# A change to a kernel

A Trainium2 kernel in raw Bass. Each change is traced through the code before it is run; then its result is given, and at the end why.

## The inputs

From the reference program:

~~~python
D_MODEL = 1024
BATCH = 1
SEQ = 2048
DEPTH = 1
DEC_BATCH = 8
DEC_SEQ = 1
PAST_LEN = 16384
PAGE_SIZE = 128
D_MIX = D_MODEL
W_A = D_MIX // 2
W_B = D_MIX - W_A
CHUNK = 128
H_A = 4
P_A = W_A // H_A
GROUP_B = 16
G_B = W_B // GROUP_B
N_STATE = 64
D_IN = 2 * W_A + W_B
N_EXPERTS = 16
N_EXPERT_GROUPS = 4
EXPERTS_PER_GROUP = N_EXPERTS // N_EXPERT_GROUPS
TOP_K = 2
D_FF_EXPERT = D_MODEL // 4
DEEPNORM_ALPHA = (2 * DEPTH) ** 0.25
DEEPNORM_BETA = (8 * DEPTH) ** -0.25
LN_EPS = 1e-5
DT_MIN = 1e-3
DT_MAX = 1e-1
kernel_name = "hymba_gmlp_s5_sharedrouter_moe_step"
~~~

The reference program's inputs, by name, type and shape:

~~~text
x_prompt: float32 [1, 2048, 1024]
x_sample: float32 [8, 1, 1024]
state_ssm_re: float32 [1, 8, 32, 64]
state_ssm_im: float32 [1, 8, 32, 64]
w_in: float32 [1, 1024, 1536]
w_out: float32 [1, 1024, 1024]
ln_v_g: float32 [1, 512]
ln_v_b: float32 [1, 512]
w_s: float32 [1, 4, 128, 128]
b_s: float32 [1, 4, 128]
ssm_a_re: float32 [1, 32, 64]
ssm_a_im: float32 [1, 32, 64]
ssm_log_dt: float32 [1, 32]
ssm_b_re: float32 [1, 32, 64, 16]
ssm_b_im: float32 [1, 32, 64, 16]
ssm_c_re: float32 [1, 32, 16, 64]
ssm_c_im: float32 [1, 32, 16, 64]
ssm_d: float32 [1, 32, 16]
w_glu: float32 [1, 32, 16, 16]
b_glu: float32 [1, 32, 16]
ln1_g: float32 [1, 1024]
ln1_b: float32 [1, 1024]
ln2_g: float32 [1, 1024]
ln2_b: float32 [1, 1024]
w_router: float32 [1024, 16]
router_bias: float32 [16]
w_gate: float32 [1, 16, 1024, 256]
w_up: float32 [1, 16, 1024, 256]
w_down: float32 [1, 16, 256, 1024]
~~~

## The kernel

This version passes the check below. Parts that the changes do not touch are left out, as marked.

~~~python
from contextlib import ExitStack, contextmanager
import concourse.bass as bass
from concourse import mybir
P = 128
F32 = mybir.dt.float32
I32 = mybir.dt.int32
F32R = mybir.dt.float32r
HIGH = -4096
PARTS = ((0, 0), (0, 1), (1, 0))
U32 = mybir.dt.uint32
ACT = mybir.ActivationFunctionType
ALU = mybir.AluOpType
AX = mybir.AxisListType.X
D = 1024
KD = D // P
SEQ = 2048
NS = 8
# ... lines 18 to 20 left out
G, Q, N = 32, 16, 64
# ... lines 22 to 25 left out
SUP = 512
NSUP = SEQ // SUP
KS = SUP // L
CH = SEQ // P
# ... lines 30 to 32 left out
ALPHA = 2.0 ** 0.25
# ... lines 34 to 37 left out
class Place:
    END = 229344
    def __init__(self, nc, at):
        self.nc, self.at = nc, at
    def __call__(self, name, shape, dt=F32):
        size = 4
        for n in shape[1:]:
            size *= n
        assert self.at + size <= self.END, f"{name} ends at {self.at + size}"
        tensor = self.nc.alloc_sbuf_tensor_at(name, shape, dt, offset=self.at)
        self.at += -(-size // 32) * 32
        return tensor
class Chain:
    def __init__(self, engine, sem):
        self.engine, self.sem, self.n, self.base = engine, sem, 0, None
# ... lines 53 to 64 left out
        self.before, self.per = self.n, per
        self.base, self.n = i * per + self.before, 0
    def leave(self, times):
        assert self.n == self.per, f"{self.n} steps an iteration, not {self.per}"
        self.base, self.n = None, self.before + times * self.per
def hybrid_step(nc, a, o):
    ctx = ExitStack()
    with ctx, nc.allow_non_contiguous_dma(reason="small parameters are laid out by state"):
        KB = 1024
        keep = Place(nc, 17408)
        def sb(name, shape, dt=F32, where=keep):
            return where(name, shape, dt)
# ... lines 77 to 80 left out
        def sems(names):
            return [phase_sem(n) for n in names.split()]
# ... lines 83 to 89 left out
        def dram(name, shape, dt=F32):
            return nc.dram_tensor(name, shape, dt).ap()
        u_dram = dram("u_blocks", [2, WA, HALF, K])
        us_dram = dram("u_sample", [WA, NS])
        sq_dram = dram("sq_mats", [PAIRS, P, 2, 4 * P])
        k_dram = dram("k_lags", [(L + HALF - 1) * Q, WA])
        XH = 2 * P
        NH = SEQ // XH
        xt_dram = [dram(f"x_turned_{n}", [NH, P, KD * (XH + NS)]) for n in ("high", "low")]
        XW = D + E
        x1_dram = dram("x1_rows", [SEQ + NS, XW])
# ... lines 101 to 107 stand in the diff
        ya_r = sb("ya_r", [P, CH, FT * P], F32R, where=Place(nc, ya_at))
        ya_u = sb("ya_u", [P, CH, FT * P], where=Place(nc, ya_at))
        early_at = keep.at
        p_re, p_im = sb("p_re", [P, L + 1, PAIRS]), sb("p_im", [P, L + 1, PAIRS])
# ... lines 112 to 115 left out
        cb_low, cb_high = (sb(f"cb_{n}", [P, PAIRS * 2 * Q], F32R, where=Place(nc, cb_at + i * PAIRS * 2 * Q * 4))
                           for i, n in enumerate(("low", "high")))
# ... lines 118 to 125 left out
        base = keep.at
# ... lines 127 to 159 left out
        with phase() as ph:
# ... lines 161 to 165 left out
            (id_zero, id_ready, w_v_in, xs_in, prm_in, b_in, c_in, d_in,
# ... lines 167 to 169 left out
             wv_high, wv_low, wv_low_dve) = sems("""id_zero id_ready w_v_in
# ... lines 171 to 190 left out
            wd_high, wd_low = sems("a_wd_high a_wd_low")
# ... lines 192 to 347 left out
            def _(act):
# ... lines 349 to 357 left out
                def w_high(f, ws=(0, 1)):
                    for w in ws:
                        act.wait_ge((w_xs_in, w_u_in)[w][f], 16)
                        nc.scalar.copy(w_hi[w][:, :, f * P:(f + 1) * P], w_raw[w][:, :, f * P:(f + 1) * P]).then_inc(w_hi_set, 1)
                def u_tile(i, f):
# ... lines 363 to 369 left out
                    for j, s, m in units_at(i * FT + f, 1):
                        act.wait_ge(wd_ld[s], m * 16 + 16)
                        nc.scalar.copy(wd_part(s, 1, True), wd_part(s, 0, False)).then_inc(wd_high, 1)
# ... lines 373 to 415 left out
            def _(dve):
                v = nc.vector
                ch = Chain(dve, dch)
                T = [tm[:, k, :] for k in range(16)]
                def low(c):
# ... lines 421 to 544 left out
                zr, zi = (x.unsqueeze(2).broadcast_to(sh) for x in (T[12], T[14]))
# ... lines 546 to 1046 left out
        with phase() as ph:
# ... lines 1048 to 1063 left out
            ts = sb("ts", [P, 4, PAIRS, NS], where=pt)
# ... lines 1065 to 1068 left out
            fin = sb("fin", [P, 2, PAIRS], where=pt)
# ... lines 1070 to 1161 left out
            def _(act):
# ... lines 1163 to 1173 left out
                for p in range(PAIRS):
# ... lines 1175 to 1177 left out
                    if p % 2 == 0:
                        act.wait_ge(wd_ld[p // 2 % CS], p // 4 * 16 + 16)
                        nc.scalar.copy(wd_hi[p // 2 % CS][:], wd_raw[p // 2 % CS][:]).then_inc(wd_high, 1)
# ... lines 1181 to 1186 left out
                def gate(n):
# ... lines 1188 to 1190 left out
                    nc.scalar.activation(sg[:, n % SG, :], pgl[n % 3], ACT.Sigmoid, bias=bglu[:, n // 4:n // 4 + 1]).then_inc(glu_sig, 1)
                def round_pieces(ns):
                    act.wait_ge(wg_ld, GUNITS * 16)
                    for n in ns:
                        nc.scalar.copy(wg_hi[n][:], wg_raw[n][:]).then_inc(wg_high, 1)
# ... lines 1196 to 1198 left out
                nc.scalar.copy(yts[:, 0], pst[1][:, 0, 0:FT * NS].rearrange("p (f s) -> p f s", s=NS)).then_inc(ys_copied, 1)
# ... lines 1200 to 1202 left out
                for f in range(FT):
                    nc.scalar.activation(yts[:, 1, f, :], pst[1][:, 0, 64 + f * NS:64 + (f + 1) * NS], ACT.Sigmoid,
                                         bias=bglu[:, f:f + 1]).then_inc(gs_sig, 1)
# ... lines 1206 to 1214 left out
                for k in range(WO_C):
                    nc.scalar.copy(wo[0][:, k, :], w_out[:, k, :]).then_inc(wo_high, 1)
                    gate(14 + k)
            @block.vector
            def _(dve):
# ... lines 1220 to 1234 left out
                def last_state(pair):
                    dve.wait_ge(h_set, 2 * pair + 2)
                    v.tensor_copy(fin[:, :, pair:pair + 1], hst[:, pair % 2, :, K:K + 1]).then_inc(fin_set, 1)
# ... lines 1238 to 1244 left out
                def carried_products():
                    dve.wait_ge(h0_turned, 1)
                    for k, (x, y) in enumerate([(lam_re, was_re), (lam_im, was_im), (lam_re, was_im), (lam_im, was_re)]):
                        v.tensor_tensor(ts[:, k], x, y, ALU.mult).then_inc(h0_set, 1)
# ... lines 1249 to 1287 left out
                v.tensor_tensor(h0[:, 0], ts[:, 0], bus[:, 0], ALU.add).then_inc(hs_set, 1)
                v.tensor_tensor(h0[:, 1], ts[:, 2], bus[:, 1], ALU.add).then_inc(hs_set, 1)
# ... lines 1290 to 1310 left out
                def out_low(k):
                    dve.wait_ge(wo_high, k + 1)
                    v.tensor_tensor(wo[1][:, k, :], w_out[:, k, :], wo[0][:, k, :].bitcast(F32), ALU.subtract).then_inc(wo_low, 1)
# ... lines 1314 to 1323 left out
            def _(pe):
# ... lines 1325 to 1349 left out
                def carried_states(pair):
# ... lines 1351 to 1353 left out
                    for r in range(2):
                        for g in range(2):
                            rows = slice(g * N, (g + 1) * N)
# ... lines 1357 to 1444 left out
        TILES = CH + 1
        BIG = 1e30
        ROWS = SEQ + NS
        NT = (2 * ROWS + E * (P - 1)) // P
        GS = 4
# ... lines 1450 to 1455 stand in the diff
        i48, i128 = sb("i48", [P, NT], where=steady), sb("i128", [P, P], where=steady)
        id1, xslot = sb("id1", [P, TILES], where=steady), sb("xslot", [1, NT], where=steady)
        padrow, ones_e = sb("padrow", [P, NT], where=steady), sb("ones_e", [P, E], where=steady)
        below = sb("below", [P, P], F32R, where=steady)
        late_ones = Place(nc, base - P * 4 - 32)
        ones2, less = sb("ones2", [P, P], F32R, where=late_ones), sb("less", [2, 1], where=late_ones)
        assert late_ones.at <= base
        CHOICES = {6: (0, 4), 10: (4, 4), 13: (8, 3)}
        LAST = sum(n for _, n in CHOICES.values())
        comb = sb("comb", [P, TILES, E], where=steady)
        cum = sb("cum", [P, LAST + 1, E], F32R, where=steady)
        ones_f = sb("ones_f", [P, P], where=Place(nc, late.at))
        assert steady.at <= mixs_at + 2 * WA * 4
        def out_stage(ph):
            pt = Place(nc, base)
            z = sb("z", [P, 2, D], where=pt)
            x1 = sb("x1", [P, 2, D], where=pt)
            ax1 = sb("ax1", [P, 2, D], where=pt)
            x1t = sb("x1t", [P, 2, KD, P], where=pt)
            assert pt.at == base + 32 * KB
            pt = Place(nc, base + 128 * KB)
            mixt = [sb(f"mixt_{n}", [P, 2, KD, P], F32R, where=pt) for n in ("high", "low")]
            g1_row, b1_row = sb("g1_row", [P, D], where=pt), sb("b1_row", [P, D], where=pt)
            st = sb("st1", [P, 2, 2, 6], where=pt)
            spare = sb("spare_d", [P, 1], where=pt)
# ... lines 1481 to 1486 stand in the diff
            oh1, oh2 = oh12[:, 0], oh12[:, 1]
            msk = sb("msk", [P, TILES + 1, E], F32R, where=kept)
            gate_k = sb("gate_k", [P, 2, TILES], where=kept)
            assert kept.at <= k_lag_at + 2 * WA * 4
# ... lines 1491 to 1498 left out
            part_k = sb("part_k", [P, 2, SEL, E], where=Place(nc, early_at))
            assert 2 * SEL * E * 4 <= cb_at - early_at
            RG = P // 4
            w_r = sb("w_r", [P, KD, RG], where=tmp_s)
            late_d = Place(nc, late.at + P * 4)
            rq, fold = sb("rq", [P, P], where=late_d), sb("fold", [P, E], where=late_d)
            assert tmp_s.at <= base - P * 4 - 32
            po = [[ph.enter_context(nc.psum_tensor(f"p_out{i}{n}", [P, SUP], F32)) for n in range(2)] for i in range(2)]
            pt_xx = ph.enter_context(nc.psum_tensor("p_x1t", [P, 2, 4, P], F32))
            ptr = [pt_xx[:, h] for h in range(2)]
            p_ls = ph.enter_context(nc.psum_tensor("p_router", [P, NT], F32))
            prt = p_ls[:, 0:E]
# ... lines 1511 to 1519 stand in the diff
            wd_high, wd_low = sems("d_wd_high d_wd_low")
            FIRST_D = AUNITS + BUNITS + CUNITS + GUNITS
            STEPS_D, used, left = {}, {}, NUNITS - FIRST_D
# ... lines 1523 to 1527 left out
            assert left == 0, left
# ... lines 1529 to 1536 left out
            ax1_stored = [phase_sem(f"ax1_stored{i}") for i in range(2)]
            comb_stored = phase_sem("comb_stored")
            def combine(gp, ch, lo, n):
                at = slice(lo, lo + n)
# ... lines 1541 to 1545 left out
            QW = D // 4
            def mixer(p):
                return (y[:, bass.ds(p - 1, 1)].rearrange("p o f n -> p (o f) n") for y in (ya, yb))
            def out_sync(sp, early):
                sp.wait_ge(out_stored, 64)
                sp.dma_start(z[0:NS, 0, :], a["x_sample"][:, 0, :]).then_inc(z_in[0], 16)
# ... lines 1552 to 1557 stand in the diff
                    sp.dma_start(z[:, b, :], a["x_prompt"][0, bass.ds(p * P + P, P), :]).then_inc(z_in[b], 16)
                def stores(p, b):
                    rows = bass.ds(p * P - P, P)
# ... lines 1561 to 1576 stand in the diff
                        sp.wait_ge(wd_st[p % 2], landed(p - 4, 2, 32))
                    for u, t in STEPS_D[p]:
                        sp.dma_start(raw_of(t), wd_src[u // 4, :, u % 4]).then_inc(wd_ld[p % 2], 16)
                def units_out(p):
                    sp.wait_ge(wd_low, landed(p, 1, 1))
                    for u, t in STEPS_D[p]:
                        for h in range(2):
                            sp.dma_start(wd_dram[h][u // 4, :, u % 4 * SUP:(u % 4 + 1) * SUP],
                                         (high_of, low_of)[h](t).bitcast(F32)).then_inc(wd_st[p % 2], 16)
                for p in range(2, CH + 1):
                    if p == CH:
                        sp.wait_ge(o_prod, CH + 1)
# ... lines 1589 to 1596 left out
                        units_out(p - 2)
                    if p - 2 in CHOICES:
                        lo, n = CHOICES[p - 2]
                        sp.wait_ge(comb_set, list(CHOICES).index(p - 2) + 1)
# ... lines 1601 to 1606 stand in the diff
                for s in (x1_stored, ax1_stored):
                    sp.wait_ge(s[0], (CH // 2 + 1) * 16)
                sp.wait_ge(x1_stored[1], CH // 2 * 16)
                sp.wait_ge(ax1_stored[1], (CH // 2 + 2) * 16)
            def out_gpsimd(gp):
                def low(c, b, n=P):
                    for h, src in enumerate(mixer(c)):
                        part = slice(h * FT, (h + 1) * FT)
                        gp.wait_ge(mix_high, c * 2 + h + 1)
                        gp.tensor_tensor(mixt[1][:, b, part, 0:n], src, mixt[0][:, b, part, 0:n].bitcast(F32),
                                         ALU.subtract).then_inc(mix_low, 1)
# ... lines 1618 to 1623 stand in the diff
                for g in range(1, 4):
                    part = ident[:, 0:E] if g == 1 else fold[:]
                    gp.tensor_tensor(fold[:], part, ident[:, g * RG:g * RG + E], ALU.add).then_inc(fold_set, 1)
                    gp.wait_ge(fold_set, g + 1)
                gp.memset(scores[:], 1.0).then_inc(sc_zero, 1)
                gp.memset(live[:], 1.0).then_inc(sc_zero, 1)
                gp.wait_ge(sc_zero, 2)
                gp.affine_select(out=live[:], in_=live[:], compare_op=ALU.is_ge, fill=0.0, base=NS - 1,
                                 pattern=[[0, 1]], channel_multiplier=-1).then_inc(sel_set, 1)
                io = dict(allow_small_or_imprecise_dtypes=True)
                gp.dma_start(rb[:], bass.AP(tensor=a["router_bias"].tensor, offset=0, ap=[[0, P], [1, E]])).then_inc(rb_in, 16)
                gp.iota(w4[:], [[-1, EG]], base=EG, channel_multiplier=0, **io).then_inc(sel_set, 1)
                gp.iota(w16_[:], [[-1, E]], base=E, channel_multiplier=0, **io).then_inc(sel_set, 1)
                for part in (oh1, oh2, gate_k):
                    gp.memset(part[:], 0.0).then_inc(sel_set, 1)
                gp.wait_ge(sel_set, 6)
                gp.tensor_copy(msk[:, 0:TILES], oh1[:]).then_inc(sel_set, 1)
                gp.tensor_copy(msk[:, TILES:], oh1[:, 0:1]).then_inc(sel_set, 1)
                gp.tensor_copy(cum[:, 0:1], oh1[:, 0:1]).then_inc(sel_set, 1)
                gp.memset(neg_half[:], -0.5).then_inc(half_set, 1)
                gp.wait_ge(half_set, 1)
# ... lines 1645 to 1648 left out
                gp.iota(i48[:], [[1, NT]], base=0, channel_multiplier=0, **io).then_inc(consts, 1)
                gp.iota(i128[:], [[2, P]], base=1 - P, channel_multiplier=0, **io).then_inc(consts, 1)
                gp.iota(id1[:], [[P, TILES]], base=1, channel_multiplier=1, **io).then_inc(consts, 1)
                gp.iota(padrow[:], [[0, NT // 2], [P, 2]], base=ROWS + 1, channel_multiplier=1, **io).then_inc(consts, 1)
                gp.iota(xslot[:], [[0, NT // GS], [XW, GS]], base=D, channel_multiplier=0, **io).then_inc(consts, 1)
                gp.memset(ones_f[:], 1.0).then_inc(consts, 1)
                gp.memset(ones_e[:], 1.0).then_inc(consts, 1)
                gp.iota(less[:], [[0, 1]], base=0, channel_multiplier=-1, **io).then_inc(consts, 1)
                gp.wait_ge(consts, 8)
                gp.tensor_copy(ones2[:], ones_f[:]).then_inc(consts, 1)
                gp.wait_ge(consts, 9)
                gp.affine_select(out=ones_f[:], in_=ones_f[:], compare_op=ALU.is_gt, fill=0.0, base=0,
                                 pattern=[[1, P]], channel_multiplier=-1).then_inc(consts, 1)
                gp.wait_ge(consts, 10)
                gp.tensor_copy(below[:], ones_f[:]).then_inc(consts, 1)
                ch = Chain(gp, dgch)
                gp.wait_ge(sel_set, 9)
                def count(step):
                    lo, n = CHOICES[step]
                    gp.wait_ge(chosen, list(CHOICES).index(step) + 1)
                    combine(gp, ch, lo, n).then_inc(comb_set, 1)
# ... lines 1670 to 1676 left out
                low(CH, 0)
# ... lines 1678 to 1680 left out
                gp.sem_inc(cum_set, 1)
                root(CH, 0)
            def out_scalar(act):
                def high(c, b, first=False, n=P):
                    if not first:
                        act.wait_ge(o_prod, c - 1)
                    for h, src in enumerate(mixer(c)):
                        nc.scalar.copy(mixt[0][:, b, h * FT:(h + 1) * FT, 0:n], src).then_inc(mix_high, 1)
                def tile(c, b, half, n=P):
# ... lines 1690 to 1696 stand in the diff
                        act.wait_ge(rq_prod, c - 1)
                    nc.scalar.copy(x1t[:, b, 0:4, 0:n], ptr[0][:, :, 0:n]).then_inc(x1t_act, 1)
                    if c == CH - 1:
                        nc.scalar.copy(x1t[:, b, 4:8, 0:n], ptr[1][:, :, 0:n]).then_inc(x1t_dve, 1)
                def parts(p, n=P):
                    act.wait_ge(rq_prod, p + 1)
                    if p:
                        act.wait_ge(r_prod, p)
                    nc.scalar.copy(rq[:, 0:n], prq[:, 0:n]).then_inc(rq_set, 1)
                def score(p, n=P):
                    act.wait_ge(r_prod, p + 1)
                    tile_row = CH if isinstance(p, int) and p == 0 else p - 1
                    nc.scalar.activation(scores[0:n, tile_row, :], prt[0:n, :], ACT.Sigmoid).then_inc(r_set, 1)
                def w_high(ks):
                    for k in ks:
                        nc.scalar.copy(wo[0][:, k, :], w_out[:, k, :]).then_inc(wo_high, 1)
                act.wait_ge(out_stored, 64)
                act.sem_inc(mix_high, 2)
# ... lines 1715 to 1724 left out
                act.wait_ge(sc_zero, 1)
                score(0, NS)
                def units(p):
# ... lines 1728 to 1730 left out
                    for u, t in STEPS_D[p]:
                        nc.scalar.copy(high_of(t), raw_of(t)).then_inc(wd_high, 1)
# ... lines 1733 to 1746 left out
            def out_vector(dve):
                v = nc.vector
                ch = Chain(dve, ddch)
                def select(lo, n, have, sample=False, rows=P):
                    dve.wait_ge(r_set, have)
                    tt, ts, stt, rd = v.tensor_tensor, v.tensor_scalar, v.scalar_tensor_tensor, v.tensor_reduce
# ... lines 1753 to 1791 left out
                    if not sample:
                        gates()
                        ch(tt(ms, o1, o2, ALU.add))
                        dve.sem_inc(chosen, 1)
# ... lines 1796 to 1801 left out
                    dve.sem_inc(chosen, 1)
                    gates()
                    ch.settle()
                    dve.sem_inc(gates_set, 1)
                def residual(c, b, half, n=P, halves=(0, 1)):
                    dve.wait_ge(z_in[b], (half + 1) * 16)
                    if 1 in halves:
                        dve.wait_ge(o_prod, c + 1)
                    else:
                        dve.wait_ge(o_half, 1)
                    for m in halves:
                        cols = slice(m * SUP, (m + 1) * SUP)
                        v.scalar_tensor_tensor(z[0:n, b, cols], z[0:n, b, cols], ALPHA, po[b][m][0:n, :], ALU.mult,
                                               ALU.add).then_inc(z_set, 1)
                def sums(c, b, n=P, halves=(0, 1)):
                    dve.wait_ge(z_set, c * 2 + 1 + halves[-1])
                    for m in halves:
                        ch.mark(v.bn_stats(st[0:n, b, m, :], z[0:n, b, m * SUP:(m + 1) * SUP]))
                def norm(c, b, first, half, n=P, summed=False):
# ... lines 1821 to 1826 left out
                    if not first:
                        dve.wait_ge(x1_stored[b], half * 16)
                        dve.wait_ge(ax1_set, c - 1)
# ... lines 1830 to 1834 left out
                def turn(c, b, first=False, n=P):
                    dve.wait_ge(x1_turned, c + 1)
                    if not first:
                        dve.wait_ge(rq_prod, c - 1)
                    v.tensor_copy(x1t[:, b, 4:8, 0:n], ptr[1][:, :, 0:n]).then_inc(x1t_dve, 1)
                for k in range(WO_C, KD):
                    dve.wait_ge(wo_high, k + 1 - WO_C)
                    dve.wait_ge(raw_read, k + 1 - WO_C)
                    v.tensor_tensor(wo[1][:, k, :], w_out[:, k, :], wo[0][:, k, :].bitcast(F32), ALU.subtract).then_inc(wo_low, 1)
# ... lines 1844 to 1851 left out
                dve.wait_ge(o_prod, 1)
                for g in range(4):
# ... lines 1854 to 1856 left out
                    if g % 2:
                        mm.then_inc(z_set, 1)
# ... lines 1859 to 1863 left out
                for c in range(2, CH):
# ... lines 1865 to 1868 left out
                    if c == 4:
                        dve.wait_ge(sel_set, 9)
                        dve.wait_ge(rb_in, 16)
                        dve.wait_ge(consts, 11)
# ... lines 1873 to 1881 left out
            def out_tensor(pe):
                t = nc.tensor
                def out(c, b, first, n=P, halves=(0, 1)):
                    pe.wait_ge(mix_low, c * 2 + 2)
                    if not first:
                        pe.wait_ge(z_set, c * 2 - 2)
# ... lines 1888 to 1892 left out
                    mm.then_inc(o_prod if 1 in halves else o_half, 1)
                def turn(c, b, first, n=P):
                    pe.wait_ge(x1_set, c + 1)
                    if not first:
                        pe.wait_ge(x1t_act, c)
                        pe.wait_ge(x1t_dve, c)
# ... lines 1899 to 1901 left out
                def route(c, b, first, n=P):
                    pe.wait_ge(x1t_act, c + 1)
                    pe.wait_ge(x1t_dve, c + 1)
                    if not first:
                        pe.wait_ge(rq_set, c)
# ... lines 1907 to 1909 left out
                    mm.then_inc(rq_prod, 1)
                def gather_parts(c, first, n=P):
                    pe.wait_ge(rq_set, c + 1)
                    if not first:
                        pe.wait_ge(r_set, c)
                    t.matmul(prt[0:n, :], rq[:, 0:n], fold[:], start=True, stop=True).then_inc(r_prod, 1)
# ... lines 1916 to 1920 left out
                for k in range(WO_C, KD):
                    sample_block(k, w_out, k == WO_C, False).then_inc(raw_read, 1)
# ... lines 1923 to 1925 left out
                mm.then_inc(o_prod, 1)
                pe.wait_ge(mix_low, 4)
                for k in range(KD):
                    if k >= WO_C:
                        pe.wait_ge(wo_low, k + 1 - WO_C)
# ... lines 1931 to 1934 left out
                mm.then_inc(o_prod, 1)
                turn(0, 0, True, NS)
                out(2, 0, False)
                pe.wait_ge(wr_in, 16)
                pe.wait_ge(fold_set, 4)
# ... lines 1940 to 1959 left out
                pe.wait_ge(z_set, CH * 2)
# ... lines 1961 to 1967 left out
        with phase() as ph:
# ... lines 1969 to 1979 left out
            hot = sb("hot", [P, 2, TILES, NT], F32R, where=Place(nc, base + 53 * KB))
            ROW_PARTS = ((0, 9), (9, TILES))
            warm = tmp("warm", [P, 1])
            assert pt.at <= base + 2 * D * 4, pt.at - base
            rowhot = sb("rowhot", [P, 2, TILES, P], F32R, where=Place(nc, base + 35 * KB))
            g_idx, s_idx = sb("g_idx", [P, NT], U32, where=late), sb("s_idx", [P, NT], U32, where=late)
# ... lines 1986 to 1988 left out
            assert small.at <= base + 53 * KB
            tab_e = sb("tab_e", [P, E], I32, where=late)
            spare, nothing = sb("spare_e", [P, 1], where=late), sb("nothing", [P, 1], where=late)
# ... lines 1992 to 2012 stand in the diff
            wd = [sb(f"wd_{n}", [P, 2, KD * FF], F32R, where=rows) for n in ("high", "low")]
            assert rows.at <= ya_at + 32 * KB
            pt = Place(nc, base + 53 * KB)
            wgu = sb("wgu", [P, 2, 2, GU], F32R, where=pt)
            junk = sb("junk", [P, D], where=Place(nc, base + 43 * KB))
# ... lines 2018 to 2035 stand in the diff
            (nothing_set, cnt_prod, tables_set, hot_set, list_prod, lists_set, raw_ready, wd_ready, hi_set, prep_done,
             edch, gi_set, si_set, x_turned, xt_hi, xt_lo, gu_prod, silu_set, h_set, h_turned, ht_set, d_prod, yo_act,
             yo_dve, te_set, row2_in, half_set, var_set, rstd_set, g_set, centred, scaled, shifted, y_stored,
             tile_set, tile_turned, diag_set, lift_prod, lifted, b_split, mean_set, ssq_set, fdch, spun, ht_high, low_set, lst_set, row_set, rowf_set, hot_ids, comb_set, comb_in, egch) = sems("""nothing_set cnt_prod tables_set2 hot_set list_prod
             lists_set raw_ready wd_ready w_high_set prep_done edch gi_set si_set xg_turned xg_act xg_dve gu_prod silu_set hh_set h_turned
             ht_set d_prod yo_act yo_dve te_set row2_in half2_set var2_set rstd2_set g_set centred scaled shifted
             y_stored tile_set tile_turned diag_set lift_prod lifted b_split mean_set ssq_set fdch spun ht_high w_low_set lst_set row_set rowf_set hot_ids comb_set2 comb_in egch""")
            acc_in = [phase_sem(f"acc_in{c}") for c in range(TILES)]
            gu_in = [phase_sem(f"gu_in{i}") for i in range(2)]
            wd_in = [phase_sem(f"wd_in{i}") for i in range(2)]
# ... lines 2046 to 2052 stand in the diff
            def shifts(n):
                return sum(k in "NS" for k in KINDS[:n + 1])
            def lifts(n):
                return sum(k in "PQ" for k in KINDS[:n + 1])
            def by_act(n):
                return sum(k in "SQ" for k in KINDS[:n + 1])
            def lift_rows(m):
                return [x[:, :] for x in pd] if m % 2 else [x.rearrange("p m f -> p (m f)") for x in pg]
            PAIRED = [(n, ORDER[n:n + 2]) for n in range(0, TILES, 2)]
            def tokens(c):
                return NS if c == CH else P
# ... lines 2064 to 2066 left out
            def _(sp):
# ... lines 2068 to 2094 left out
                sp.wait_ge(comb_set, 1)
                sp.dma_start(x1_dram[LAST * P:SEQ, D:].rearrange("(t p) e -> p t e", p=P), comb[:, LAST:CH, :]).then_inc(comb_in, 16)
                sp.dma_start(x1_dram[SEQ:, D:], comb[0:NS, CH, :]).then_inc(comb_in, 16)
# ... lines 2098 to 2110 left out
                        raw_landed(e + 1)
                    sp.wait_ge(d_prod, free)
                    down(e)
                    down_landed(e)
# ... lines 2115 to 2121 stand in the diff
                    sp.wait_ge(added[n], real[n])
                rows_in([c for c in ORDER if c < EARLY or c == CH])
                sp.wait_ge(prep_done, NT)
                sp.wait_ge(x_turned, NT)
                sp.wait_ge(h_set, NT - 2)
                for dst, name in ((g2_row, "ln2_g"), (b_both, "ln2_b"), (b2_row, "ln2_b")):
                    sp.dma_start(dst[:], bass.AP(tensor=a[name].tensor, offset=0, ap=[[0, dst.shape[0]], [1, D]])).then_inc(row2_in, 16)
                rows_in([c for c in ORDER if EARLY <= c < CH])
                for n, c in enumerate(ORDER):
                    if KINDS[n] in "PQ":
# ... lines 2132 to 2134 left out
                    if c == CH:
                        sp.dma_start(o["y_sample"][:, 0, :], row_of(c)).then_inc(y_stored, 16)
                    else:
                        sp.dma_start(o["y_prompt"][0, c * P:(c + 1) * P, :], row_of(c)).then_inc(y_stored, 16)
                sp.wait_ge(y_stored, TILES * 16)
            @block.gpsimd
            def _(gp):
                out_gpsimd(gp)
                gp.wait_ge(chosen, len(CHOICES) + 1)
# ... lines 2144 to 2157 left out
                def add(i, b, first):
# ... lines 2159 to 2164 left out
                    gp.wait_ge(yo_act, i + 1)
                    gp.wait_ge(yo_dve, i + 1)
                    gp.tensor_tensor(spare[:], nothing[:], nothing[:], ALU.add)
                    gp.indirect_dma_start(acc_dram, bass.IndirectOffsetOnAxis(ap=si[:, b:b + 1], axis=0),
                                          yo[:, b, :], None, compute_op=ALU.add).then_inc(added[b], 16)
                gp.wait_ge(gates_set, 1)
                combine(gp, Chain(gp, egch), LAST, TILES - LAST).then_inc(comb_set, 1)
# ... lines 2172 to 2186 left out
                def shift(n):
                    r, row = tokens(ORDER[n]), row_of(ORDER[n])
                    gp.wait_ge(scaled, shifts(n))
                    gp.tensor_tensor(row, row, b2_row[0:r, :], ALU.add).then_inc(shifted, 1)
# ... lines 2191 to 2195 left out
                gp.memset(half2[:], -0.5).then_inc(half_set, 1)
                gp.wait_ge(half_set, 1)
# ... lines 2198 to 2216 left out
            def _(dve):
# ... lines 2218 to 2221 left out
                dve.wait_ge(ax1_set, CH + 1)
                tt, ts, stt, rd = v.tensor_tensor, v.tensor_scalar, v.scalar_tensor_tensor, v.tensor_reduce
# ... lines 2224 to 2245 left out
                for lo, hi in ROW_PARTS:
                    for k in range(2):
                        sh = [P, hi - lo, P]
                        tt(rowhot[:, k, lo:hi], i128[:].unsqueeze(1).broadcast_to(sh),
                           rowf[:, k, lo:hi].unsqueeze(2).broadcast_to(sh), ALU.is_equal).then_inc(row_set, 1)
# ... lines 2251 to 2254 left out
                ts(tab_e[:], te[:], 1.0, None, ALU.add).then_inc(te_set, 1)
                def prep(i, slot, cs):
                    for c in cs:
                        at = slice(c * QG, (c + 1) * QG)
                        dve.wait_ge(hi_set, i * 4 + 4 + c + 1)
                        low = tt(wgu[:, slot, 1, at], raw[:, slot, at], wgu[:, slot, 0, at].bitcast(F32), ALU.subtract)
                        low.then_inc(prep_done if c == 3 else low_set, 1)
                prep(-1, 1, range(2))
                dve.wait_ge(list_prod, 1)
                ts(g_idx[:], p_ls[:, :], -1.0, 0.0, ALU.add, ALU.max).then_inc(lists_set, 1)
                ts(lst[:], p_ls[:, :], -1.0, None, ALU.add).then_inc(lst_set, 1)
# ... lines 2266 to 2274 left out
                ts(tab[0:1, 4, :], tix[:], 2.0, float(E), ALU.add, ALU.min).then_inc(te_set, 1)
                def turn(i, b):
                    for h in range(2):
                        part = slice(h * 4, h * 4 + 4)
                        dve.wait_ge(xt_hi, i * 2 + h + 1)
                        low = tt(xl[:, b, part, :], pt_x[h], xh[:, b, part, :].bitcast(F32), ALU.subtract)
                    low.then_inc(xt_lo, 1)
# ... lines 2282 to 2287 left out
                def tail(i, b, first):
                    dve.wait_ge(ht_high, i + 1)
                    tt(ht[1][:, b], pt_h[:, :, :], ht[0][:, b].bitcast(F32), ALU.subtract).then_inc(ht_set, 1)
                def result(i, b, first):
# ... lines 2292 to 2298 stand in the diff
                    at = dve.value_load(tab[0:1, 5, bass.ds(i, 1)], min_val=D, max_val=GS * XW - 1)
                    if not last:
                        prep(i, slot, range(1))
                    if begun:
# ... lines 2303 to 2336 left out
                    step(NT - 2 + b, b, last=b == 1)
                result(NT - 2, 0, False)
                tail(NT - 1, 1, False)
                dve.wait_ge(b_split, 1)
# ... lines 2341 to 2346 stand in the diff
                    if n in AHEAD:
                        dve.wait_ge(ssq_set, by_act(n))
                        ts(var2[0:r, n:n + 1], ssq2[0:r, n:n + 1], 1.0 / D, EPS, ALU.mult, ALU.add).then_inc(var_set, 1)
                        return
                    dve.wait_ge(acc_in[c], 16)
                    for m in range(2):
                        fin.mark(v.bn_stats(st2[0:r, n, m, :], row[:, m * SUP:(m + 1) * SUP]))
                    fin.settle()
                    v.memset(spare2[:], 0.0)
                    fin(v.bn_aggr(ag2[0:r, n, :], st2[0:r, n]))
                    ts(var2[0:r, n:n + 1], ag2[0:r, n, 1:2], EPS, None, ALU.add).then_inc(var_set, 1)
                def centre(n):
                    c = ORDER[n]
                    r, row = tokens(c), row_of(c)
                    g = pt_xx[0:r].rearrange("p h k n -> p (h k n)")
                    if n in AHEAD:
# ... lines 2363 to 2373 stand in the diff
            def _(act):
                def turn_b(i, b):
                    act.wait_ge(x_turned, i + 1)
                    for h in range(2):
                        nc.scalar.copy(xh[:, b, h * 4:h * 4 + 4, :], pt_x[h]).then_inc(xt_hi, 1)
                def high(slot):
                    for c in range(4):
                        at = slice(c * QG, (c + 1) * QG)
                        nc.scalar.copy(wgu[:, slot, 0, at], raw[:, slot, at]).then_inc(hi_set, 1)
                def quarter(i, slot, c):
# ... lines 2384 to 2388 left out
                    nc.scalar.copy(wgu[:, slot, 0, at], raw[:, slot, at]).then_inc(hi_set, 1)
# ... lines 2390 to 2398 left out
                def hidden_high(i, b, first):
# ... lines 2400 to 2402 left out
                    nc.scalar.copy(ht[0][:, b], pt_h[:, :, :]).then_inc(ht_high, 1)
# ... lines 2404 to 2421 left out
                    nc.scalar.activation(sl[:, b, :], pg[b][:, 0, :], ACT.Silu).then_inc(silu_set, 1)
                    if not last and (begun or b):
                        turn_b(i + 1, 1 - b)
                def result(i, b, first):
# ... lines 2426 to 2432 stand in the diff
                act.wait_ge(hot_set, 2)
                for c in range(TILES):
                    nc.scalar.mul(hot[:, :, c, :], hot[:, :, c, :].bitcast(F32), id1[:, c:c + 1]).then_inc(hot_ids, 1)
                nc.scalar.activation(warm[:], id1[:, 0:1], ACT.Silu)
# ... lines 2437 to 2449 left out
                act.wait_ge(row2_in, 48)
                nc.scalar.copy(b_high[:], b_both[:]).then_inc(b_split, 1)
                for h in range(2):
# ... lines 2453 to 2468 stand in the diff
                    act.wait_ge(centred, n + 1)
                    nc.scalar.mul(row, row, rstd2[0:r, n:n + 1]).then_inc(scaled, 1)
                def lift(n):
                    m, row = lifts(n), row_of(ORDER[n])
# ... lines 2473 to 2479 stand in the diff
                        if m not in LIFTED:
                            scale(m)
# ... lines 2482 to 2488 stand in the diff
                    if m in LIFTED:
                        lift(m)
            @block.tensor
            def _(pe):
# ... lines 2493 to 2500 left out
                pe.wait_ge(chosen, len(CHOICES) + 1)
                pe.wait_ge(cum_set, 1)
# ... lines 2503 to 2554 left out
                def down(i, b, first):
# ... lines 2556 to 2559 left out
                    if not first:
                        pe.wait_ge(yo_act, i)
                        pe.wait_ge(yo_dve, i)
# ... lines 2563 to 2593 left out
                pe.wait_ge(yo_act, NT)
                pe.wait_ge(yo_dve, NT)
# ... lines 2596 to 2622 left out
~~~

## The check

Each version is built for the chip and then run in the instruction-level simulator with its race detector on. The run must end, and the outputs must be finite and agree with the reference within bounds. A version can fail by a data race, a semaphore race, a deadlock, NaN or inf, wrong values, a read of memory that it has not written, or a refusal by the build. The simulator fills memory that was never written with NaN and refuses most reads of bytes that still belong to an earlier tile. The race detector takes semaphore waits and drains, with what follows from them, as order. Queue order serves between TensorE's matmuls and transposes, except in the row-tile case below; on another engine it does not order a compute instruction's write after an earlier compute instruction's read, whatever the distance. It also counts as data races, when nothing orders them, two engines on one PSUM bank and 32-partition quadrant, reads included; two matmuls from different row tiles of one tiling mode into one bank and quadrant; and two Pool instructions in which different Q7 cores both read or both write the same 16 partitions, the cores being counted from each operand's start partition. A wait on an engine's compute instruction covers its earlier compute instructions. Most reads of SBUF or PSUM bytes last written under another tensor's name are refused, padding included.

## Change 1, to the kernel above

~~~diff
--- before.py
+++ after.py
@@ -101,7 +101,8 @@
         wd_dram = [dram(f"w_down_{n}", [E, P, 4 * SUP]) for n in ("high", "low")]
         wd_src = a["w_down"][0].rearrange("e (p k) (h f) -> e p (k h) f", p=P, h=2)
         NUNITS = 4 * E
-        acc_dram = dram("acc_rows", [SEQ + NS + 2 * P, D])
+        AW = D + 2
+        acc_dram = dram("acc_rows", [SEQ + NS + 2 * P, AW])
         ident = sb("ident", [P, P])
         ya_at = keep.at
         ya = sb("ya", [P, CH, FT, P])
@@ -1450,6 +1451,7 @@
         NT += -NT % GS
         late = Place(nc, base + 153 * KB)
         scores = sb("scores", [P, TILES, E], where=late)
+        sum1 = sb("sum1", [P, TILES], where=late)
         GU = 2 * KD * FF
         QG = GU // 4
         steady = Place(nc, mixs_at)
@@ -1481,6 +1483,7 @@
             ag = sb("ag1", [P, 2, 2], where=pt)
             rs = sb("rs1", [P, 2, 2], where=pt)
             neg_half = sb("neg_half", [P, 1], where=pt)
+            zeros = sb("zeros", [P, CH + 2, 2], where=pt)
             assert pt.at <= base + 153 * KB, pt.at - base
             kept = Place(nc, k_lag_at)
             oh12 = sb("oh12", [P, 2, TILES, E], where=kept)
@@ -1511,9 +1514,9 @@
             pt_h = ph.enter_context(nc.psum_tensor("p_parts", [P, 2, P], F32))
             prq = pt_h[:, 0]
             (row_in, wr_in, half_set, mix_high, mix_low, o_prod, z_set, var_set, rstd_set, x1_set, ax1_set, x1_turned, x1t_act,
-             x1t_dve, r_prod, r_set, sc_zero, ddch, rb_in, sel_set, consts, wo_high, wo_low, rq_prod, rq_set, fold_set, chosen, comb_set, dgch, o_half, raw_read, cum_set, gates_set) = sems("""row1_in wr_in half_set mix_high mix_low o_prod z_set var1_set
+             x1t_dve, r_prod, r_set, sc_zero, ddch, rb_in, sel_set, consts, wo_high, wo_low, rq_prod, rq_set, fold_set, chosen, comb_set, dgch, o_half, raw_read, cum_set, gates_set, zeros_set, sums_zero) = sems("""row1_in wr_in half_set mix_high mix_low o_prod z_set var1_set
              rstd1_set x1_set ax1_set x1_turned x1t_act x1t_dve r_prod r_set sc_zero ddch
-             rb_in sel_set consts wo_high wo_low rq_prod rq_set fold_set chosen comb_set dgch o_half raw_read cum_set gates_set""")
+             rb_in sel_set consts wo_high wo_low rq_prod rq_set fold_set chosen comb_set dgch o_half raw_read cum_set gates_set zeros_set sums_zero""")
             z_in = [phase_sem(f"z_in{i}") for i in range(2)]
             x1_stored = [phase_sem(f"x1_stored{i}") for i in range(2)]
             wd_ld, wd_st = ([phase_sem(f"d_wd_{k}{i}") for i in range(2)] for k in ("in", "stored"))
@@ -1552,6 +1555,9 @@
                 sp.dma_start(z[:, 1, :], a["x_prompt"][0, 0:P, :]).then_inc(z_in[1], 16)
                 for dst, name in ((g1_row, "ln1_g"), (b1_row, "ln1_b")):
                     sp.dma_start(dst[:], bass.AP(tensor=a[name].tensor, offset=0, ap=[[0, P], [1, D]])).then_inc(row_in, 16)
+                sp.wait_ge(zeros_set, 1)
+                sp.dma_start(acc_dram[0:SEQ + 2 * P, D:].rearrange("(t p) e -> p t e", p=P), zeros[:]).then_inc(sums_zero, 16)
+                sp.dma_start(acc_dram[SEQ + 2 * P:, D:], zeros[0:NS, 0, :]).then_inc(sums_zero, 16)
                 sp.dma_start(w_r[:, :, 0:E], a["w_router"].rearrange("(k p) e -> p k e", p=P)).then_inc(wr_in, 16)
                 def rows_in(p, b):
                     sp.wait_ge(x1_set, p + 1)
@@ -1561,16 +1567,16 @@
                     sp.wait_ge(x1_set, p + 1)
                     sp.dma_start(x1_dram[rows, 0:D], x1[:, b, :]).then_inc(x1_stored[b], 16)
                     sp.wait_ge(ax1_set, p + 1)
-                    sp.dma_start(acc_dram[rows, :], ax1[:, b, :]).then_inc(ax1_stored[b], 16)
+                    sp.dma_start(acc_dram[rows, 0:D], ax1[:, b, :]).then_inc(ax1_stored[b], 16)
                 rows_in(0, 0)
                 sp.dma_start(x1_dram[SEQ:, 0:D], x1[0:NS, 0, :]).then_inc(x1_stored[0], 16)
                 sp.wait_ge(ax1_set, 1)
-                sp.dma_start(acc_dram[SEQ:SEQ + NS, :], ax1[0:NS, 0, :]).then_inc(ax1_stored[0], 16)
+                sp.dma_start(acc_dram[SEQ:SEQ + NS, 0:D], ax1[0:NS, 0, :]).then_inc(ax1_stored[0], 16)
                 rows_in(1, 1)
                 stores(1, 1)
                 for n in range(2):
                     rows = slice(SEQ + NS + n * P, SEQ + NS + n * P + P)
-                    sp.dma_start(acc_dram[rows, :], ax1[:, 1, :]).then_inc(ax1_stored[1], 16)
+                    sp.dma_start(acc_dram[rows, 0:D], ax1[:, 1, :]).then_inc(ax1_stored[1], 16)
                 def units_in(p):
                     sp.wait_ge(mix_low, p * 2 + 2)
                     if landed(p - 4, 2, 32):
@@ -1601,6 +1607,7 @@
                         sp.dma_start(x1_dram[lo * P:(lo + n) * P, D:].rearrange("(t p) e -> p t e", p=P),
                                      comb[:, lo:lo + n, :]).then_inc(comb_stored, 16)
             def out_sync_end(sp):
+                sp.wait_ge(sums_zero, 32)
                 sp.wait_ge(comb_stored, len(CHOICES) * 16)
                 for b in range(2):
                     sp.wait_ge(wd_st[b], landed(CH + b, 2, 32))
@@ -1618,6 +1625,7 @@
                 def root(c, b, n=P):
                     gp.wait_ge(var_set, c + 1)
                     gp.tensor_tensor(rs[0:n, b, 1:2], rs[0:n, b, 0:1], neg_half[0:n], ALU.pow).then_inc(rstd_set, 1)
+                gp.memset(zeros[:], 0.0).then_inc(zeros_set, 1)
                 gp.sem_inc(mix_low, 2)
                 low(1, 1)
                 gp.memset(w_r[:, :, E:], 0.0).then_inc(fold_set, 1)
@@ -1690,7 +1698,9 @@
                     act.wait_ge(x1_set, c + 1)
                     if half is not None:
                         act.wait_ge(ax1_stored[b], half * 16 + 32 * b)
-                    nc.scalar.mul(ax1[0:n, b, :], x1[0:n, b, :], ALPHA).then_inc(ax1_set, 1)
+                    row = CH if c == 0 else c - 1
+                    nc.scalar.activation(ax1[0:n, b, :], x1[0:n, b, :], ACT.Copy, scale=ALPHA,
+                                         accum_out=sum1[0:n, row:row + 1]).then_inc(ax1_set, 1)
                 def turned(c, b, half, n=P):
                     act.wait_ge(x1_turned, c + 1)
                     if half is not None:
@@ -1992,21 +2002,22 @@
             gi, si = sb("gi", [P, GS], U32, where=late), sb("si", [P, 2], U32, where=late)
             pt = Place(nc, base)
             xh, xl = sb("xg_high", [P, 2, KD, P], F32R, where=pt), sb("xg_low", [P, 2, KD, P], F32R, where=pt)
-            yo = sb("yo", [P, 2, D], where=pt)
+            yo = sb("yo", [P, 2, AW], where=pt)
             sl = sb("sl", [P, 2, FF], where=pt)
             hh = sb("hh", [P, 2, FF], where=pt)
             ht = [sb(f"ht_{n}", [P, 2, 2, P], F32R, where=pt) for n in ("high", "low")]
-            assert pt.at <= base + 32 * KB
+            yo_over = 32
+            assert pt.at <= base + 32 * KB + yo_over
             pt = Place(nc, base + 35 * KB)
             xg_all = sb("xg", [P, GS * XW], where=pt)
             xg = xg_all[:].rearrange("p (s n) -> p s n", s=GS)
             assert pt.at <= base + 51 * KB + 512
             rows = Place(nc, base + 35 * KB)
             g2_row, b2_row = sb("g2_row", [P, D], where=rows), sb("b2_row", [P, D], where=rows)
-            rows = Place(nc, base + 32 * KB)
+            rows = Place(nc, base + 32 * KB + yo_over)
             st2, ag2 = sb("st2", [P, TILES, 2, 6], where=rows), sb("ag2", [P, TILES, 2], where=rows)
             var2, rstd2 = sb("var2", [P, TILES], where=rows), sb("rstd2", [P, TILES], where=rows)
-            sum2, low2, ssq2 = (sb(n, [P, TILES], where=rows) for n in ("sum2", "low2", "ssq2"))
+            low2, ssq2 = (sb(n, [P, TILES], where=rows) for n in ("low2", "ssq2"))
             spare2, half2 = sb("spare2", [P, 1], where=rows), sb("half2", [P, 2], where=rows)
             assert rows.at <= base + 35 * KB
             rows = Place(nc, ya_at)
@@ -2018,18 +2029,20 @@
             raw = sb("w_raw", [P, 2, GU], where=pt)
             assert pt.at <= base + 153 * KB
             zi_at = base + 53 * KB + 2 * GU * 4
-            zi = sb("zi", [P, TILES, D], where=Place(nc, zi_at))
             EARLY = 4
-            assert early_at + EARLY * D * 4 <= late_ones.at - P * 4 - 32
-            zi_early = sb("zi_early", [P, EARLY, D], where=Place(nc, early_at))
+            zi = sb("zi", [P, TILES - EARLY, AW], where=Place(nc, zi_at + EARLY * D * 4 - 128))
+            assert early_at + EARLY * AW * 4 <= late_ones.at - P * 4 - 32
+            zi_early = sb("zi_early", [P, EARLY, AW], where=Place(nc, early_at))
             rows = Place(nc, zi_at)
             b_high, b_parts = (sb(n, [2, D], F32R, where=rows) for n in ("b_high", "b_parts"))
             diag = sb("diag", [P, 2, P], where=rows)
-            assert rows.at <= zi_at + EARLY * D * 4
-            b_both = sb("b_both", [2, D], where=Place(nc, zi_at + 3 * D * 4))
-            assert rows.at <= zi_at + 3 * D * 4
+            b_both = sb("b_both", [2, D], where=rows)
+            assert rows.at <= zi_at + EARLY * D * 4 - 128
+            assert zi_at + EARLY * D * 4 - 128 + (TILES - EARLY) * AW * 4 <= base + 153 * KB
+            def summed_row(c):
+                return zi_early[0:tokens(c), c, :] if c < EARLY else zi[0:tokens(c), c - EARLY, :]
             def row_of(c):
-                return zi_early[0:tokens(c), c, :] if c < EARLY else zi[0:tokens(c), c, :]
+                return summed_row(c)[:, 0:D]
             pg = [po[1][i][:].rearrange("p (m f) -> p m f", m=2) for i in range(2)]
             pt_x = [pt_xx[:, h] for h in range(2)]
             pd = po[0]
@@ -2046,7 +2059,9 @@
             added = [phase_sem(f"added{i}") for i in range(2)]
             BY_ACT = 9
             ORDER = [CH, *range(CH)]
-            KINDS = "NPNQNQNQNQNQNQNQP"
+            KINDS = "NPNQNQSQNQSQNQSQQ"
+            FIRST_STATS = 4
+            GROUPS = ((0, EARLY), (EARLY, 9), (9, CH))
             LIFTED = [n for n in range(TILES) if KINDS[n] in "PQ"]
             AHEAD = [n for n in range(TILES) if KINDS[n] in "SQ"]
             assert len(KINDS) == TILES
@@ -2115,7 +2130,7 @@
                 def rows_in(cs):
                     for c in cs:
                         n = tokens(c)
-                        sp.dma_start(row_of(c), acc_dram[c * P:c * P + n, :]).then_inc(acc_in[c], 16)
+                        sp.dma_start(summed_row(c), acc_dram[c * P:c * P + n, :]).then_inc(acc_in[c], 16)
                 sp.wait_ge(te_set, 3)
                 real = [sp.value_load(tab_r[0:1, n:n + 1], min_val=16, max_val=NT * 8) for n in range(2)]
                 for n in range(2):
@@ -2292,7 +2307,7 @@
                     dve.wait_ge(d_prod, i + 2)
                     if not first:
                         dve.wait_ge(added[b], (i - b) * 8)
-                    v.tensor_copy(yo[:, b, SUP:D], pd[1][:, :]).then_inc(yo_dve, 1)
+                    ts(yo[:, b, SUP:D], pd[1][:, :], 1.0, 0.0, ALU.mult, ALU.add, accum_out=yo[:, b, D + 1:AW]).then_inc(yo_dve, 1)
                 def step(i, b, begun=2, last=False):
                     if not last:
                         slot = dve.value_load(tab[0:1, 2, bass.ds(i, 1)], min_val=0, max_val=1)
@@ -2341,6 +2356,14 @@
                 stt(b_parts[:], b_high[:].bitcast(F32), less[:, 0:1], b_both[:], ALU.mult, ALU.add).then_inc(b_split, 1)
                 result(NT - 1, 1, False)
                 fin = Chain(dve, fdch)
+                def means(lo, hi):
+                    for c in range(lo, hi):
+                        dve.wait_ge(acc_in[c], 16)
+                    rows = zi_early[:, lo:hi] if hi <= EARLY else zi[:, lo - EARLY:hi - EARLY]
+                    low = low2[:, lo + 1:hi + 1]
+                    fin(tt(low, rows[:, :, D], rows[:, :, D + 1], ALU.add))
+                    fin(tt(low, low, sum1[:, lo:hi], ALU.add))
+                    ts(low, low, -1.0 / D, None, ALU.mult).then_inc(mean_set, 1)
                 def stats(n):
                     c = ORDER[n]
                     r, row = tokens(c), row_of(c)
@@ -2363,11 +2386,15 @@
                         stt(row, row, low2[0:r, n:n + 1], g, ALU.add, ALU.mult).then_inc(centred, 1)
                     else:
                         stt(row, row, ag2[0:r, n, 0:1], g, ALU.subtract, ALU.mult).then_inc(centred, 1)
+                means(0, EARLY)
                 for n, cs in PAIRED:
                     for m in range(n, n + len(cs)):
                         stats(m)
                     if n == 0:
+                        means(*GROUPS[1])
                         dve.wait_ge(g_set, 2)
+                    if n == 2:
+                        means(*GROUPS[2])
                     for m in range(n, n + len(cs)):
                         centre(m)
             @block.scalar
@@ -2426,7 +2453,7 @@
                     act.wait_ge(d_prod, i + 2)
                     if not first:
                         act.wait_ge(added[b], (i - b) * 8)
-                    nc.scalar.copy(yo[:, b, 0:SUP], pd[0][:, :]).then_inc(yo_act, 1)
+                    nc.scalar.activation(yo[:, b, 0:SUP], pd[0][:, :], ACT.Copy, accum_out=yo[:, b, D:D + 1]).then_inc(yo_act, 1)
                 out_scalar(act)
                 act.wait_ge(raw_ready, 1)
                 high(1)
@@ -2453,16 +2480,12 @@
                     nc.scalar.copy(pt_x[h].rearrange("p k n -> p (k n)"), g2_row[:, h * SUP:(h + 1) * SUP]).then_inc(g_set, 1)
                 result(NT - 1, 1, False)
                 def act_stats(n):
-                    c, m = ORDER[n], by_act(n)
+                    c = ORDER[n]
                     r, row = tokens(c), row_of(c)
                     act.wait_ge(acc_in[c], 16)
-                    nc.scalar.activation(junk[0:r, :], row, ACT.Copy, accum_out=sum2[0:r, n:n + 1]).then_inc(mean_set, 1)
-                    act.wait_ge(mean_set, 2 * m - 1)
-                    nc.scalar.mul(low2[0:r, n:n + 1], sum2[0:r, n:n + 1], -1.0 / D).then_inc(mean_set, 1)
-                    act.wait_ge(mean_set, 2 * m)
+                    act.wait_ge(mean_set, 1 + [lo <= c < hi for lo, hi in GROUPS].index(True))
                     nc.scalar.activation(junk[0:r, :], row, ACT.Square, bias=low2[0:r, n:n + 1],
                                          accum_out=ssq2[0:r, n:n + 1]).then_inc(ssq_set, 1)
-                    act.wait_ge(ssq_set, m)
                 def scale(n):
                     r, row = tokens(ORDER[n]), row_of(ORDER[n])
                     act.wait_ge(rstd_set, n // 2 + 1)
@@ -2473,7 +2496,7 @@
                     act.wait_ge(lift_prod, m)
                     for h, part in enumerate(lift_rows(m)):
                         nc.scalar.copy(row[:, h * SUP:(h + 1) * SUP], part).then_inc(lifted, 1)
-                for n in AHEAD[:2]:
+                for n in AHEAD[:FIRST_STATS]:
                     act_stats(n)
                 for n, cs in PAIRED:
                     for m in range(n, n + len(cs)):
@@ -2482,7 +2505,7 @@
                     for m in range(n - 2, n):
                         if m in LIFTED:
                             lift(m)
-                    for m in AHEAD[n // 2 + 2:n // 2 + 3]:
+                    for m in AHEAD[n // 2 + FIRST_STATS:n // 2 + FIRST_STATS + 1]:
                         act_stats(m)
                 n, cs = PAIRED[-1]
                 for m in range(n, n + len(cs)):
~~~

### Trace

1. Hunks in order.
 - `acc_dram` grows to AW = D + 2 = 1026 columns.
 - `sum1` [P, 17] is added in `late`, and `zeros` [P, 18, 2] in the out stage.
 - Semaphores `zeros_set` and `sums_zero` are added. Two DMAs zero columns D and D+1, the row stores narrow to `0:D`, and `out_sync_end` waits for 32.
 - Pool memsets `zeros` first.
 - `tile` on ScalarE becomes a Copy with scale ALPHA and `accum_out` into `sum1`.
 - `yo` widens to AW, the scratch after it moves 32 bytes, and `sum2` goes.
 - `zi` holds 13 rows of AW, and the first, tile 4's, starts 128 bytes earlier than it did. `zi_early` widens, `b_both` moves, and `summed_row` is new.
 - KINDS changes; FIRST_STATS and GROUPS are new.
 - Both `result` functions write partial sums into `yo`.
 - `means` on VectorE replaces ScalarE's mean chain, and the self-waits in `act_stats` go.

2. Names and counts in the semaphore hunk. Both sides gain `zeros_set, sums_zero` at the end, so the pairing holds.

3. Zeroing. `acc_dram[0:SEQ + 2 * P, D:]` is 2304 rows = 18 × 128, and `zeros` has CH + 2 = 18. The remainder is 2312 − 2304 = 8 = NS rows, taken from `zeros[0:NS, 0, :]`. Every row is covered, dump rows included. The row stores write `0:D` and the zeroing writes `D:`, so the DRAM bytes are disjoint. SP waits `zeros_set` ≥ 1 first. Both DMAs add 16, and `sp.wait_ge(sums_zero, 32)` needs the full sum, which is what the Trainium skill's DMA page requires before the data counts as landed. This wait stands beside the `x1_stored` and `ax1_stored` waits, so whatever orders the accumulates after those stores covers these too.

4. Space for `zeros`. From base+128 KB: `mixt` is 16384 and two rows are 8192, giving 152 KB. Then st1 96, spare 32, ag1 32, rs1 32, neg_half 32, zeros 160 = 384 ≤ 1024. The assert holds.
 Does the early memset hit bytes a previous phase still uses? SP and ScalarE both begin with `wait_ge(out_stored, 64)`, and `low(1, 1)` waits `mix_high` ≥ 3, so it follows that wait. `gp.memset(zeros[:], 0.0)` stands before `low(1, 1)` and has no such wait. Where the sources of the `out_stored` DMAs lie is in left-out lines. No overlap is shown, so this stays a risk and is not a finding.

5. `sum1`. `row = CH if c == 0 else c - 1` maps 0→16, 1→0 and 16→15. This matches `score`, where tile 0 is the sample. The accumulator adds the fp32 results, so it sums ALPHA·x1, which is exactly what `ax1` holds. The accumulator output is overwritten, not added to: the old `sum2` was used without a memset. `late` continues after `sum1` with a 96-byte shift; its total against END cannot be formed.

6. `yo` and scratch. 2 × 1026 × 4 = 8208, rounded to 8224: 32 more than before, and `yo_over` is 32. The sum is 8192·2 + 8224 + 2048·2 + 4096 = 32 KB + 32, which meets the assert. From there st2 832, ag2 160, four × 96, and two × 32 make 1440, below 35 KB.
 Is the new tail of `ht` low, in bytes formerly held by st2, safe from earlier readers? VectorE writes it after `ht_high`, which follows PE work far later than the output matmuls. That closes it.

7. Partial sums. ScalarE writes `yo[:, b, D:D + 1]` and VectorE writes `yo[:, b, D + 1:AW]`, both before `yo_act`/`yo_dve`, which Pool awaits before the indirect DMA of `yo[:, b, :]`. All 1026 columns are written. The VectorE form uses mult by 1.0 and add 0.0, so out is the copy and the sum starts at 0. It has one PSUM input, which is legal. The gated results and ax1 both enter the total, so D + (D+1) + `sum1` is the row sum.

8. `zi`. It starts at base + 87040 + 16256 = base + 103296, and 13 × 4104 = 53352 ends at base + 156648 ≤ 156672 (153 KB). `b_high`, `b_parts` and `b_both` at 4096 each plus `diag` 1024 make 13312 ≤ 16256.
 Do the 128 bytes taken from the end of `wgu[:, 1, 0]` race? The last quarter is written by ScalarE and read by VectorE's c == 3 step, which increments `prep_done`; SP waits `prep_done` ≥ NT before the late rows. PE reads the high and low parts of a slot in the same block, and the low part already lay under `zi` behind the same waits. The old `b_both` lay over those high bytes as well, on two partitions. No new ordering is needed.
 `zi_early` is 16416 against 16384; its limit depends on left-out sizes.

9. KINDS. "NPNQNQSQNQSQNQSQQ" has 17 letters. LIFTED is 1, 3, …, 15, 16: nine, as before. N or S stands on 0, 2, …, 14: eight, as before, so `shifts` and `lifts` keep their counts. AHEAD is 3, 5, 6, 7, 9, 10, 11, 13, 14, 15, 16: eleven.
 `BY_ACT = 9` did not match the old AHEAD count of seven either; the printed lines use `by_act`.

10. Schedule of ScalarE against VectorE. Before the loop ScalarE does 3, 5, 6, 7. After pairs 0, 2, 4, 6, 8, 10, 12 it does 9, 10, 11, 13, 14, 15, 16. The needs of `ssq_set` are: pair 2→1, pair 4→2, pair 6→4 (four done), pair 8→5 (done after pair 0), pair 10→7 (after pair 4), pair 12→8 (after 6), pair 14→10 (after 10), pair 16→11 (after 12). Each is met before ScalarE itself waits `rstd_set` for that pair.
 `mean_set`: n=3 is c=2 and waits 1; n=5, 6, 7, 9 are c=4..8 and wait 2; n=10 and later are c≥9 and wait 3. `means` runs before the pairs, after the stats of pair 0, and after the stats of pair 2, always before the centres ScalarE needs. ScalarE's wait for 2 ahead of its loop needs only `acc_in` and VectorE's stats of 0 and 1. `g_set` was issued earlier. No cycle.

11. `means` data. `low2[:, lo + 1:hi + 1]` is column n = c + 1, and `sum1[:, lo:hi]` is column c: they match. `fin(...)` serves elsewhere before a dependent read (`bn_aggr`, then `ts` on ag2), so the in-place steps are ordered. VectorE's later read of `low2` in `centre` follows `ssq_set`, whose ScalarE instruction awaited `mean_set`.

12. Removed waits in `act_stats`. `act.wait_ge(ssq_set, m)` is gone, so the Squares for n = 6 and 7 write all of `junk` in turn. Does that conflict? Nothing reads `junk`. The pair is write after write on one engine. ScalarE is strict FIFO by the Trainium skill's PSUM page, and the check's stated exclusion on such an engine is a write after an earlier read. No such read of `junk` exists. The `ssq2` columns are disjoint. The row is read by Square and rewritten by VectorE only after `ssq_set`, and by `scale` after `centred`. The Trainium skill does not say how the detector treats this write pair, so it is the most doubtful spot.

13. Weighing. Counts, layout and ordering close. The riskiest new access is the repeated write of `junk` without a wait; it has no reader, and in-order execution leaves only the last write. The unguarded memset of `zeros` comes second, with no overlap shown. A data race would be the likeliest failure. The forecast is a pass with real doubt.

Verdict before the run: it passes the check (chance of passing: 60 in 100).

### Result

The version failed with a data race.

~~~text
RaceCondition: Single-core race (core 0)
WRITE(zi_6300) without proper synchronization with prior op READ(w_raw_6299) which is DVE instruction #1781, but this WRITE is only synchronized with DVE instructions through #1777. The current op is SDMA packets on HWDGE queue of SP (qSPDynamicHW) engines 0,1,2,3,4,5,6,7 (#504 on engine 0).
Prior Instruction I-8923 : DVE TensorTensor out=[dt.float32r@wgu_6297_set:R[DVE_tmp_8940][[16384, 128], [1, 1024]]] in=[dt.float32@w_raw_6299_set:R[DVE_tmp_8928][[8192, 128], [1, 1024]], dt.float32@wgu_6297_set:R[DVE_tmp_8934][[16384, 128], [1, 1024]]] op=AluOpType.subtract  update:S[prep_done]++1
Current Instruction I-6877 :  SP DMACopy wait:S[added1]>=R[SP_tmp_load_tab_r_6271_6866] out=[dt.float32@zi_6300_set+12312:[[13338, 8], [1, 1026]]] in=[dt.float32@acc_rows_set+2101248:[[1026, 8], [1, 1026]]] queue=qSPDynamicHW mode=Copy oob_is_err=True cce_op=AluOpType.bypass single_packet=False ant_dge_precooked=True  update:S[acc_in16]+=16
~~~

## Trying a fix

The message sets SP's write of `zi`, added to `acc_in16`, against VectorE's read of `w_raw` for `prep_done`. The write is ordered after VectorE only through #1777; the read is #1781. Offset 12312 is 12 × 1026: the sample's row. `w_raw` ends at base + 54272 + 65536 + 32768 = base + 152576. The change's `zi = sb("zi", [P, TILES - EARLY, AW], ...)` puts that row at base + 103296 + 49248 = base + 152544, over the last 32 bytes of slot 1. Before, it began at base + 152576, so it could load ahead of `prep_done`. The repair must clear those bytes or load later. Only 4096 bytes remain below `late`, but `means` never reads the sample's two sums, so D columns suffice and the early load stays. The other early rows lie in `zi_early`; later ones follow `prep_done`.

~~~diff
--- before.py
+++ after.py
@@ -2031,5 +2031,8 @@
             zi_at = base + 53 * KB + 2 * GU * 4
             EARLY = 4
-            zi = sb("zi", [P, TILES - EARLY, AW], where=Place(nc, zi_at + EARLY * D * 4 - 128))
+            zi = sb("zi", [P, CH - EARLY, AW], where=Place(nc, zi_at + EARLY * D * 4 - 128))
+            zi_sample = sb("zi_sample", [P, D], where=Place(nc, pt.at))
+            assert zi_at + EARLY * D * 4 - 128 + (CH - EARLY) * AW * 4 <= pt.at
+            assert pt.at + D * 4 <= base + 153 * KB
             assert early_at + EARLY * AW * 4 <= late_ones.at - P * 4 - 32
             zi_early = sb("zi_early", [P, EARLY, AW], where=Place(nc, early_at))
@@ -2039,6 +2042,7 @@
             b_both = sb("b_both", [2, D], where=rows)
             assert rows.at <= zi_at + EARLY * D * 4 - 128
-            assert zi_at + EARLY * D * 4 - 128 + (TILES - EARLY) * AW * 4 <= base + 153 * KB
             def summed_row(c):
+                if c == CH:
+                    return zi_sample[0:NS, :]
                 return zi_early[0:tokens(c), c, :] if c < EARLY else zi[0:tokens(c), c - EARLY, :]
             def row_of(c):
@@ -2131,5 +2135,6 @@
                     for c in cs:
                         n = tokens(c)
-                        sp.dma_start(summed_row(c), acc_dram[c * P:c * P + n, :]).then_inc(acc_in[c], 16)
+                        width = D if c == CH else AW
+                        sp.dma_start(summed_row(c), acc_dram[c * P:c * P + n, 0:width]).then_inc(acc_in[c], 16)
                 sp.wait_ge(te_set, 3)
                 real = [sp.value_load(tab_r[0:1, n:n + 1], min_val=16, max_val=NT * 8) for n in range(2)]
~~~

The sample's row now takes base + 152576 to base + 156672, where it lay before the change, clear of `w_raw` and of `late`. The twelve rows of `zi` end at base + 152544, and all of them load after `prep_done`. `means` reads columns D and D + 1 only for tiles 0 to 15, and `row_of` still gives D columns. Semaphore counts stay. The remaining doubt is a later fault hidden by this one, such as around the new sums or `junk`. Chance of passing: 80 in 100.

The patched version failed with a data race.

~~~text
RaceCondition: Single-core race (core 0)
WRITE(junk_6298) without proper synchronization with prior op WRITE(junk_6298) which is Activation instruction #804, but this WRITE is only synchronized with Activation instructions through #800.
Prior Instruction I-10226 : ACT Activation wait:S[mean_set]>=1 out=[dt.float32@junk_6298_set:[[1024, 128], [1, 1024]], dt.float32@ssq2_6292_set+3:[[17, 128], [1, 1]]] in=[dt.float32@zi_early_6302_set+2052:[[4104, 128], [1, 1024]], dt.float32@low2_6291_set+3:[[17, 128], [1, 1]], 1, 0] func=ActivationFunctionType.Square  update:S[ssq_set]++1
[cut]
~~~

### A second try, on top of the first

The first try's cause held: the write into `w_raw` is gone, and a fault it had hidden now shows. The message names a write of `junk` unordered after Activation #804, order reaching only #800. The prior one is the Square with `ssq2` offset 3, so n = 3; the current instruction is cut, but the next user of `junk` is likely `act_stats(5)`. `AHEAD[:FIRST_STATS]` issues n = 3, 5, 6, 7, each writing all of `junk`. The change dropped `act.wait_ge(ssq_set, m)` and the waits on ScalarE's own mean chain; both `mean_set` waits concern VectorE. Step 12 called this pair its most doubtful spot but let it pass. Each Square needs a wait on the one before. `by_act(n)` counts the Squares issued, 1 to 11, so restoring that line serves all, and `means` remains.

~~~diff
--- before.py
+++ after.py
@@ -2492,4 +2492,5 @@
                     nc.scalar.activation(junk[0:r, :], row, ACT.Square, bias=low2[0:r, n:n + 1],
                                          accum_out=ssq2[0:r, n:n + 1]).then_inc(ssq_set, 1)
+                    act.wait_ge(ssq_set, by_act(n))
                 def scale(n):
                     r, row = tokens(ORDER[n]), row_of(ORDER[n])
~~~

The waits ask for 1, 2, 3, 4 before the loop and 5 to 11 inside it, each raised by the Square just issued, so every write of `junk` follows the last and no cycle arises. No count or address changes. `means` orders its own steps through `fin`, and VectorE waits for `ssq_set` before it rewrites a row. What remains is a hidden fault in the last pairs, whose new kinds rest partly on left-out lines. Chance of passing: 85 in 100.

The patched version passed the check.

The run confirms the patched version in the simulator, though it was not run on a chip. The patch cures both races with real order or separate bytes. It gives up part of the change: consecutive Squares on ScalarE no longer run without a wait, and the restored line also holds back a following `scale` or `lift`. A wait just before the next Square would also serve.

## Why change 1 failed

A DMA and a compute engine are ordered only by waits and drains, with what follows from them, so a row that loads early may lie only over bytes whose earlier readers and writers the waits or drains before its load cover. Before the change the sample's row cleared `w_raw`, and the `prep_done` wait guarded the later rows. The missing order is real on a chip. Whether outputs would suffer is unclear: the tiles unfinished once `real` is met may be padding, and no printed line settles it.

The second fault rests on the check's rule for one engine other than TensorE. The runs show that its queue order does not serve for a write after a write either, even when nothing reads the bytes. The removed waits on `mean_set` and `ssq_set` had chained the uses of `junk`. As no printed line reads `junk`, that race endangers no output that the printed lines show.

The trace in hindsight. Step 8 failed. It added up `zi` to base+156648 but tested only the 128 bytes taken from `wgu[:, 1, 0]`, and closed with "SP waits `prep_done` ≥ NT before the late rows". It left out the sample, which the printed `or c == CH` puts among the early rows.

Step 12 failed too. It let the unguarded repeated writes of `junk` rest on FIFO order and on the lack of a reader, and the second run refused them. It rightly named them its most doubtful spot, and step 13 called them the riskiest new access. Step 13's "Counts, layout and ordering close" falls with steps 8 and 12, for the layout and the ordering. The check excludes a write after an earlier read in so many words, but that is no licence for a write after a write.

The unguarded early `zeros` memset of step 4 stays in the patched version, which passed. The counts in steps 3, 6, 9 and 10 hold.

To carry over. When a buffer that overlays live tensors is shifted or re-indexed, recompute the byte range of each row that is loaded early, by its own index, against every tensor beneath it, and check that the waits before that particular load cover the earlier reads and writes of those bytes. Before a wait between two uses of a scratch buffer is removed, find what else orders its writes, even if nothing reads it.
